# A change to a kernel

A Trainium2 kernel in raw Bass for eight cores. Each change is traced through the code before it is run; then its result is given, and at the end why.

## The inputs

From the reference program:

~~~python
D_MODEL = 1024
BATCH = 16
SEQ = 2048
DEPTH = 2
DEC_BATCH = 8
DEC_SEQ = 32
PAST_LEN = 2048
CHUNK = 64
W_ATTN = D_MODEL // 4
W_CONV = D_MODEL // 4
W_GMLP = D_MODEL // 4
W_POOL = D_MODEL // 4
MIX_WIDTH = W_ATTN + W_CONV + W_GMLP + W_POOL
HEAD_DIM = 64
N_Q_HEADS = W_ATTN // HEAD_DIM
N_KV_HEADS = 2
Q_PER_KV = N_Q_HEADS // N_KV_HEADS
KV_WIDTH = N_KV_HEADS * HEAD_DIM
WINDOW = 128
WINDOW_CHUNKS = WINDOW // CHUNK
ROPE_THETA = 500000.0
ROT_DIM = HEAD_DIM // 4
CONV_WIDTH = 3
GMLP_CHUNK = 128
GMLP_GROUPS = 4
GMLP_GROUP_DIM = W_GMLP // GMLP_GROUPS
POOL_WINDOWS = (2, 4, 8, 16)
POOL_GROUP_DIM = W_POOL // len(POOL_WINDOWS)
POOL_HIST = max(POOL_WINDOWS) - 1
D_FF = 2816
FFN_CONV_WIDTH = 3
NORM_EPS = 1e-6
PROJ_WIDTH = W_ATTN + 2 * KV_WIDTH + 3 * W_CONV + 2 * W_GMLP + W_POOL
kernel_name = 'hybrid_streaming_encoder_step'
def setup_inputs(seed: int = 0) -> dict:
    key = jax.random.key(seed)
    ks = jax.random.split(key, 24)
    f32 = jnp.float32
    def nrm(k, shape, s):
        return jax.random.normal(k, shape, f32) * s
    return {
        'x_prompt': nrm(ks[0], (BATCH, SEQ, D_MODEL), 1.0),
        'x_sample': nrm(ks[1], (DEC_BATCH, DEC_SEQ, D_MODEL), 1.0),
        'cache_attn_k': nrm(ks[2], (DEC_BATCH, DEPTH, WINDOW, N_KV_HEADS, HEAD_DIM), 1.0),
        'cache_attn_v': nrm(ks[3], (DEC_BATCH, DEPTH, WINDOW, N_KV_HEADS, HEAD_DIM), 1.0),
        'state_conv': nrm(ks[4], (DEC_BATCH, DEPTH, CONV_WIDTH - 1, W_CONV), 1.0),
        'state_pool': nrm(ks[5], (DEC_BATCH, DEPTH, POOL_HIST, W_POOL), 1.0),
        'state_ffn_conv': nrm(ks[6], (DEC_BATCH, DEPTH, FFN_CONV_WIDTH - 1, 2 * D_FF), 1.0),
        'g_mix': 1.0 + nrm(ks[7], (DEPTH, D_MODEL), 0.01),
        'w_in': nrm(ks[8], (DEPTH, D_MODEL, PROJ_WIDTH), D_MODEL ** -0.5),
        'attn_sink': nrm(ks[9], (DEPTH, N_Q_HEADS), 0.5),
        'conv_w': nrm(ks[10], (DEPTH, CONV_WIDTH, W_CONV), CONV_WIDTH ** -0.5),
        'gmlp_ln_g': 1.0 + nrm(ks[11], (DEPTH, W_GMLP), 0.01),
        'gmlp_ln_b': nrm(ks[12], (DEPTH, W_GMLP), 0.01),
        'gmlp_w': nrm(ks[13], (DEPTH, GMLP_GROUPS, GMLP_CHUNK, GMLP_CHUNK), GMLP_CHUNK ** -0.5),
        'gmlp_b': nrm(ks[14], (DEPTH, GMLP_GROUPS, GMLP_CHUNK), 0.01),
        'pool_w': nrm(ks[15], (DEPTH, len(POOL_WINDOWS), POOL_GROUP_DIM, POOL_GROUP_DIM), POOL_GROUP_DIM ** -0.5),
        'pool_scale': 1.0 + nrm(ks[16], (DEPTH, W_POOL), 0.01),
        'w_out': nrm(ks[17], (DEPTH, MIX_WIDTH, D_MODEL), MIX_WIDTH ** -0.5),
        'g_ffn': 1.0 + nrm(ks[18], (DEPTH, D_MODEL), 0.01),
        'w_up': nrm(ks[19], (DEPTH, D_MODEL, 2 * D_FF), D_MODEL ** -0.5),
        'ffn_conv_w': nrm(ks[20], (DEPTH, FFN_CONV_WIDTH, 2 * D_FF), FFN_CONV_WIDTH ** -0.5),
        'w_down': nrm(ks[21], (DEPTH, D_FF, D_MODEL), D_FF ** -0.5),
        'g_final': 1.0 + nrm(ks[22], (D_MODEL,), 0.01),
    }
~~~

## The kernel

This version passes the check below. Parts that the changes do not touch are left out, as marked.

~~~python
import numpy as np
from contextlib import ExitStack
import concourse.bass as bass
import concourse.mybir as mybir
from concourse.bass_utils import run_bass_kernel_spmd
F32 = mybir.dt.float32
BF16 = mybir.dt.bfloat16
AF = mybir.ActivationFunctionType
AX = mybir.AxisListType
ALU = mybir.AluOpType
NCORES = 8
D = 1024
# ... lines 13 to 79 left out
        for hf in range(2):
# ... lines 81 to 91 left out
    for hf in range(2):
# ... lines 93 to 124 left out
    def inc(self, *key):
        self.n += self.step
        assert key not in self.val, key
        self.val[key] = self.n
        return self.sem, self.step
    def at(self, *key):
        return self.sem, 1 if self.known is None else self.known[key]
# ... lines 132 to 144 left out
class Part:
    def __init__(self, i, x, m):
        u, l = CHAIN[i]
        self.i, self.x, self.u, self.l, self.sm, self.id = i, x, u, l, x == 1, (i, x)
        sm = self.sm
# ... lines 150 to 158 left out
        self.xT = m["xT"][2 if sm else u % 2]
# ... lines 160 to 179 left out
def final_x(i):
    return 1 if i in (0, 2) else 0
def cast(i):
    return i in (0, 2)
class Engine:
    def __init__(self, e, c):
        self.e, self.c, self.m, self.s = e, c, c.m, c.s
    def piece(self, *a):
        return None
# ... lines 189 to 195 stand in the diff
        for s in range(NST + 2):
            mp = parts[s] if s < NST else []
# ... lines 198 to 203 stand in the diff
                self.slot_down(s, d, mp, fp)
        self.end()
# ... lines 206 to 211 stand in the diff
                self.fin_sq(p, 7)
        if fp:
            if len(fp) > 1 and j:
                self.up(fp[1], j - 1)
            self.f_load(s, j + 3)
            self.up(fp[0], j)
            self.f_store(s, j)
# ... lines 219 to 224 left out
        if op and 1 <= j < 5:
            for c in (2 * j - 2, 2 * j - 1):
                self.fin_store(op[0], c)
                if mp:
                    self.x_load(mp[0], c)
# ... lines 230 to 238 left out
        main, both = mp[0], len(mp) > 1
        if s == 2 and j == 5:
            self.state_mix(mp[1])
        if j < 3:
            self.m_store(s, j)
        for p in mp:
            if 6 <= j < 10:
# ... lines 246 to 253 stand in the diff
            self.norm_hn(main, "M", 2 * (j - 10))
            self.norm_hn(main, "M", 2 * (j - 10) + 1)
        if j == 13 and both:
            self.norm_rs(mp[1], "M")
            for k in range(8):
                self.norm_hn(mp[1], "M", k)
        for p in mp:
            if j == 14:
                self.proj_q(p, 0)
        for p in mp:
            if j == 14:
                self.proj_q(p, 1)
            if j == 15:
                self.proj_k(p)
        if both:
            if j in (17, 19):
                for p in mp:
                    self.conv_h(p, (j - 17) // 2)
                    self.conv_c(p, (j - 17) // 2)
                    self.conv_b(p, (j - 17) // 2)
        else:
            if j in (16, 18):
                self.conv_h(main, (j - 16) // 2)
                self.conv_c(main, (j - 16) // 2)
            if j in (17, 19):
                self.conv_b(main, (j - 17) // 2)
        for p in mp:
            if p.last and j == 20 and not p.sm:
                self.state_save("k", p)
        for p in mp:
            if j in (20, 21):
                self.proj_u(p, j - 20)
        if j == 14:
            self.m_load(s, 3)
        if j == 16:
            self.m_load(s, 4)
        if j == 17:
            self.m_load(s, 5)
        if j == (20 if both else 18):
            self.m_load(s, 6)
        if j == 21:
            self.m_load(s, 7)
        if j in (17, 19, 21):
            self.m_store(s, (j - 11) // 2)
    def slot_down(self, s, d, mp, fp):
        if mp and d == 14:
            self.norm_sum(mp[0], "F", 3)
            for k in range(4 * len(mp) - 4):
                self.norm_sum(mp[1], "F", k)
            for p in mp:
                self.norm_rs(p, "F")
        if mp and d == 15:
            for p in mp:
                self.norm_hn_all(p, "F")
        if mp and 1 <= d < 5:
            self.scores(mp[0], d - 1)
        if mp and 1 <= d < 5:
            self.exps(mp[0], d - 1)
        if fp:
            if d == 0 and len(fp) > 1:
                self.up(fp[1], NJ - 1)
            self.f_load(s, NUT + d + 3)
# ... lines 316 to 319 left out
        if mp and 4 <= d < 8:
            self.back(mp[0], d - 4)
        if fp:
            for p in fp:
                self.down(p, d)
                if p.last and d == 4:
                    self.state_save("f", p)
            self.f_store(s, NUT + d)
        if fp and fp[0].l == 1 and d % 2 and d >= 3:
            for p in fp:
                self.fin_sq(p, (d - 3) // 2)
# ... lines 331 to 339 stand in the diff
            for p in mp:
                self.gelu_u(p)
            for tb in range(4):
                self.value(main, tb)
        if d == 2:
            self.value_rs(main)
        if 3 <= d < 7:
            self.softmax(main, d - 3)
            self.attend(main, d - 3)
        if 2 <= d < 6:
            self.turn(main, d - 2)
        if d == 1:
            self.pool_in(main, 0)
            self.m_store(s, 6)
            if not both:
                self.m_load(s, 8)
                self.m_load(s, 9)
        if d == 2:
            self.pool_in(main, 1)
        if d == 3:
            self.m_store(s, 7)
            if not both:
                self.m_load(s, 10)
        if d == 2:
            self.value_ln(main, 0)
            self.value_ln(main, 1)
# ... lines 366 to 373 stand in the diff
            self.gate(main, 0)
            self.gate(main, 1)
            if both:
                self.pool_in(mp[1], 0)
                self.scores(mp[1], 0)
                self.exps(mp[1], 0)
        if d == 6:
            self.pool_out(main, 0)
            self.gate(main, 2)
            self.gate(main, 3)
            self.pool_mean(main, 1)
            if both:
                self.value(mp[1], 0)
                self.softmax(mp[1], 0)
                self.m_load(s, 8)
                self.m_load(s, 9)
                self.pool_in(mp[1], 1)
        if d == 7:
            self.history(main)
            self.pool_out(main, 1)
            self.out(main, 0)
            if both:
                self.turn(mp[1], 0)
                self.pool_mean(mp[1], 0)
                self.m_load(s, 10)
                self.value_rs(mp[1])
                self.value_ln(mp[1], 0)
        if d == 8:
            if both:
                self.attend(mp[1], 0)
# ... lines 404 to 411 stand in the diff
                self.pool_out(mp[1], 1)
                self.back(mp[1], 0)
                self.out(mp[1], 0)
                self.state_ffn(mp[1])
            for p in mp:
                self.halo(p)
            self.m_store(s, 9)
        for p in mp:
# ... lines 420 to 424 left out
            if d == (4 if p.sm else 1) and p.last:
                self.state_save("c", p)
            if d == (3 if p.x == 0 else 9) and p.last:
                self.state_save("v", p)
            if d == 11 and p.last:
                self.state_save("p", p)
        if 11 <= d < 14:
            self.norm_sum(main, "F", d - 11)
        if 9 <= d < 13:
            self.norm_sq(main, "F", d - 9)
        if d == 10:
            self.m_store(s, 10)
        if d == (10 if both else 9):
            self.m_load(s, 11)
        if d == 13:
            self.m_store(s, 11)
        if 0 <= d - 10 - len(mp) + 1 < 3 and s + 1 < NST:
            self.m_load(s + 1, d - 10 - len(mp) + 1)
        if d == 13 and both:
            for k in range(4):
                self.norm_sq(mp[1], "F", k)
    def norm_hn_all(self, p, kind):
        for k in range(8):
            self.norm_hn(p, kind, k)
class Places(Engine):
    def norm_sq(self, p, kind, k):
        self.c.ring["sq"].add(kind, *p.id, k)
# ... lines 452 to 454 left out
    def value(self, p, tb):
        if p.last and tb == p.nb - 1:
            self.c.ring["stg"].add("v", *p.id)
    def scores(self, p, qb):
        self.c.ring["Pn"].add(*p.id, qb)
        self.c.ring["ast"].add(*p.id, qb)
    def turn(self, p, qb):
        for hh in range(2):
            self.c.ring["PT"].add(*p.id, qb, hh)
    def attend(self, p, qb):
        self.c.ring["On"].add(*p.id, qb)
# ... lines 466 to 471 left out
class TensorE(Engine):
    BANKS = {"nf": [7], "sx": [7], "s": [4, 5, 6]}
    def __init__(self, e, c):
        super().__init__(e, c)
        self.freed = [()] * 8
        self.count = {"up": 0, "dn": 0, "nf": 0, "m": 0, "sx": 0, "s": 0}
        self.mixer = [4, 5, 6, 7]
    def bank(self, kind, key, *freed_by):
        ring = self.mixer if kind == "m" else self.pairs if kind == "up" else self.pairs[0:2] if kind == "dn" else self.BANKS[kind]
        b = ring[self.count[kind] % len(ring)]
        self.count[kind] += 1
        for sem, v in self.freed[b]:
            self.e.wait_ge(sem, v)
        self.freed[b] = freed_by
        self.c.bank[key] = b
        return self.m["ps"][b]
    def start(self, s, mp, fp):
# ... lines 489 to 501 stand in the diff
        e.wait_ge(*s.pool_norm.at(kind, *p.id, k))
        e.matmul(b[:, 0:p.n], lhsT=self.m["ones"][:, :], rhs=self.c.ring["sq"].buf(kind, *p.id, k)[:, 0:p.n], start=k == 0, stop=k == 3).then_inc(*s.pe_norm.inc(kind, *p.id, k))
    def proj(self, p, name, block, freed, split=False):
        e, n = self.e, p.n
        e.wait_ge(*self.c.m_landed(p.i, block // 2))
        wt = self.c.m_tile(p.i, block // 2)
        b = self.bank("m", (name,) + p.id, freed)
        if not split:
            e.wait_ge(*self.s.dve_norm.at("M", *p.id, 7))
        for k in range(8):
            if split:
                e.wait_ge(*self.s.dve_norm.at("M", *p.id, k))
# ... lines 514 to 516 left out
    def proj_q(self, p, X):
        self.proj(p, "Q%d" % X, X, self.s.dve_mix.at("Q%d" % X, "shuf", *p.id), split=X == 0)
    def proj_k(self, p):
        self.proj(p, "K", 2, self.s.dve_mix.at("K", "shuf", *p.id))
    def conv_h(self, p, hf):
        self.proj(p, "H%d" % hf, 3 + 3 * hf, self.s.act_mix.at("H", hf, *p.id))
    def conv_c(self, p, hf):
        self.proj(p, "C%d" % hf, 4 + 3 * hf, self.s.dve_mix.at("C", hf, *p.id))
    def conv_b(self, p, hf):
        self.proj(p, "B%d" % hf, 5 + 3 * hf, self.s.dve_mix.at("B", hf, *p.id))
    def proj_u(self, p, hf):
        self.proj(p, "U%d" % hf, 9 + hf, self.s.act_mix.at("U", hf, *p.id))
    def value(self, p, tb):
        e, s, nt = self.e, self.s, p.nt
        e.wait_ge(*self.c.m_landed(p.i, 5))
        e.wait_ge(*self.c.m_landed(p.i, 6))
# ... lines 533 to 536 left out
        b = self.bank("m", ("V",) + p.id + (tb,), *freed)
        for k in (0, 2, 1, 3, 4, 5, 6, 7):
            h = p.hnM[:, k, tb * 128:tb * 128 + nt]
            if k == 2:
                e.matmul(b[0:nt, 0:256], lhsT=h, rhs=wa[:, 1792:2048], start=False, stop=False)
                e.matmul(b[0:nt, 256:384], lhsT=h, rhs=wb[:, 0:128], start=False, stop=False)
                continue
# ... lines 544 to 546 left out
    def gate(self, p, tb):
        e, s, m, nt, l = self.e, self.s, self.m, p.nt, p.l
        b = self.bank("m", ("G",) + p.id + (tb,), s.dve_mix.at("G", *p.id, tb))
# ... lines 550 to 562 left out
    def pool_in(self, p, hf):
        self.proj(p, "P%d" % hf, 14 + hf, self.s.act_mix.at("P", hf, *p.id))
    def pool_out(self, p, hf):
        e, s = self.e, self.s
        if p.i == 0 and p.x == 0 and hf == 0:
            e.wait_ge(*s.ld_cast.at("wpb"))
        b = self.bank("m", ("W", hf) + p.id, s.act_mix.at("W", hf, *p.id))
        e.wait_ge(*s.dve_mix.at("pooled", hf, *p.id))
        o = (p.l * 2 + hf) * 128
        e.matmul(b[:, 0:p.n], lhsT=self.m["wpb"][:, o:o + 128], rhs=p.pooled[hf][:, 0:p.n], start=True, stop=True).then_inc(*s.pe_mix.inc("W", hf, *p.id))
    def scores(self, p, qb):
        e, s, nq = self.e, self.s, 2 * p.qw
        wins = p.windows(qb)
        if qb == 0:
            e.wait_ge(*(s.act_mix if p.last else s.dve_mix).at("K", "k", *p.id))
            if p.sm:
                e.wait_ge(*s.ld_state.at("k", p.l))
            if not p.sm and p.same and not p.first:
                e.wait_ge(*s.act_mix.at("khist", *p.same))
        for hh in range(2):
            r = slice(hh * 64, (hh + 1) * 64)
            b = self.bank("s", ("S",) + p.id + (qb, hh), s.act_mix.at("S", *p.id, qb, hh))
# ... lines 585 to 589 left out
    def turn(self, p, qb):
# ... lines 591 to 594 left out
        for hh in range(2):
            b = self.bank("m", ("T",) + p.id + (qb, hh), s.act_mix.at("T", *p.id, qb, hh))
# ... lines 597 to 603 left out
    def attend(self, p, qb):
# ... lines 605 to 608 left out
        if p.sm:
            e.wait_ge(*s.ld_state.at("v", p.l))
# ... lines 611 to 620 left out
    def back(self, p, qb):
        e, s, nq = self.e, self.s, 2 * p.qw
        b = self.bank("m", ("OT",) + p.id + (qb,), s.dve_mix.at("O", *p.id, qb))
        ov = b[:, 0:256].rearrange("p (e q) -> p e q", e=2)
        on = self.c.ring["On"].buf(*p.id, qb)
        e.wait_ge(*s.dve_mix.at("On", *p.id, qb))
        for eo in p.eos:
            ins = e.matmul(ov[:, eo, 0:nq], lhsT=on[0:nq, eo].rearrange("p h d -> p (h d)"), rhs=self.m["identb"][0:nq, 0:nq], start=True, stop=True)
        ins.then_inc(*s.pe_mix.inc("OT", *p.id, qb))
    def out(self, p, c):
# ... lines 631 to 633 left out
        e.wait_ge(*self.c.m_landed(p.i, 8 + c // 2))
# ... lines 635 to 646 left out
    def up(self, p, j):
# ... lines 648 to 652 left out
        if p.sm:
            if j == 0:
                e.wait_ge(*s.dve_norm.at("F", *p.id, 7))
# ... lines 656 to 664 left out
    def up_first(self, p, wt):
        e, s, n = self.e, self.s, p.n
        b = [self.bank("up", ("up",) + p.id + (0, h), s.dve_ffn.at("halo", *p.id, 0, h)) for h in range(2)]
        for k in range(8):
            e.wait_ge(*s.dve_norm.at("F", *p.id, k))
# ... lines 670 to 678 left out
    def down_part(self, p, d, k0, k1):
# ... lines 680 to 685 left out
        b = self.m["ps"][self.c.bank[("dn",) + p.id + (c,)]]
# ... lines 687 to 691 left out
    def fin_sum(self, p):
        e, s = self.e, self.s
        b = self.bank("m", ("norm", "Y") + p.id, s.dve_fin.at("y", *p.id, 7))
        e.wait_ge(*s.pool_fin.at("acc", *p.id, 7))
        e.matmul(b[:, 0:p.n], lhsT=self.m["ones"][:, :], rhs=self.c.ring["sq"].buf("Y", *p.id, 0)[:, 0:p.n], start=True, stop=True).then_inc(*s.pe_norm.inc("Y", *p.id, 0))
class ScalarE(Engine):
    def act(self, out, in_, func, **kw):
        return self.e.activation(out=out, in_=in_, func=func, **kw)
    def ps(self, *key):
        return self.m["ps"][self.c.bank[key]]
# ... lines 702 to 704 left out
    def norm_sq(self, p, kind, k):
        e, s, n = self.e, self.s, p.n
        hn = p.hnM if kind == "M" else p.hnF
        hv = hn[:].bitcast(F32)
        if k == 0 and p.prev:
            if kind == "M":
# ... lines 711 to 715 left out
        if k == 0 and kind == "M" and self.c.fin_in(p):
            e.wait_ge(*s.pool_fin.at("acc", *self.c.fin_in(p), 7))
        for z in range(2):
            i, c = 2 * (k % 2) + z, 2 * k + z
            if kind == "F":
# ... lines 721 to 723 left out
            else:
                e.wait_ge(*self.c.x_landed(p, c))
            v = hv[:, 2 * i:2 * i + 2, :].rearrange("p a b -> p (a b)")
            self.act(v[:, 0:n], p.xT[:, c, 0:n], AF.Square).then_inc(*s.act_norm.inc("sq", kind, *p.id, c))
    def norm_rs(self, p, kind):
        e, s, n = self.e, self.s, p.n
        b = self.ps("norm", kind, *p.id)
        if p.i == 0 and p.x == 0 and kind == "M":
            e.wait_ge(*s.ld_const.at("colt"))
        e.wait_ge(*s.pe_norm.at(kind, *p.id, 3))
        self.act(b[:, 0:n], b[:, 0:n], AF.Ln, bias=self.m["colt"][:, C_EPS:C_EPS + 1], scale=1.0 / D).then_inc(*s.act_norm.inc("ln", kind, *p.id))
        e.wait_ge(*s.act_norm.at("ln", kind, *p.id))
        self.act(b[:, 0:n], b[:, 0:n], AF.Exp, scale=-0.5).then_inc(*s.act_norm.inc("rs", kind, *p.id))
    def proj_k(self, p):
        if p.last:
            e, s = self.e, self.s
            e.wait_ge(*s.dve_mix.at("K", "sum", *p.id))
            if p.same:
                self.k_free(p)
            self.act(p.kT[:, 128:128 + p.n], self.m["SC"][2][:, 0:p.n], AF.Copy).then_inc(*s.act_mix.inc("K", "k", *p.id))
# ... lines 744 to 748 left out
    def conv_h(self, p, hf):
        e, s = self.e, self.s
        e.wait_ge(*s.pe_mix.at("H%d" % hf, *p.id))
        before = self.c.conv_before(p, hf)
        if before:
            e.wait_ge(*s.dve_mix.at("C", before[0], *before[1]))
        self.act(self.m["SC"][3][:, 0:p.n], self.ps("H%d" % hf, *p.id)[:, 0:p.n], AF.Copy).then_inc(*s.act_mix.inc("H", hf, *p.id))
    def gelu_u(self, p):
        e, s = self.e, self.s
        if p.prev:
            e.wait_ge(*s.dve_mix.at("G", *p.prev, p.nb - 1))
        for hf in range(2):
            e.wait_ge(*s.pe_mix.at("U%d" % hf, *p.id))
            self.act(p.ubuf[:, hf, 0:p.n], self.ps("U%d" % hf, *p.id)[:, 0:p.n], AF.Gelu_apprx_tanh).then_inc(*s.act_mix.inc("U", hf, *p.id))
    def value(self, p, tb):
# ... lines 764 to 777 left out
    def value_rs(self, p):
        e, s, nt, nb = self.e, self.s, p.nt, p.nb
        lnr = self.m["lnr"]
        e.wait_ge(*s.dve_mix.at("mv", *p.id, nb - 1))
        self.act(lnr[0:nt, 0:nb], self.m["mv"][0:nt, 0:nb, 1], AF.Ln, bias=self.m["colt"][0:nt, C_EPS:C_EPS + 1], scale=1.0).then_inc(*s.act_mix.inc("lnl", *p.id))
        e.wait_ge(*s.act_mix.at("lnl", *p.id))
        self.act(lnr[0:nt, 0:nb], lnr[0:nt, 0:nb], AF.Exp, scale=-0.5).then_inc(*s.act_mix.inc("lnr", *p.id))
# ... lines 785 to 791 stand in the diff
    def pool_out(self, p, hf):
        e, s = self.e, self.s
        e.wait_ge(*s.pe_mix.at("W", hf, *p.id))
        if hf == 0 and p.prev:
            e.wait_ge(*s.pe_mix.at("wo", *p.prev, 7))
        k = p.col(C_PSC, hf)
        self.act(p.mixT[:, 6 + hf, 0:p.n], self.ps("W", hf, *p.id)[:, 0:p.n], AF.Identity, scale=self.m["colt"][:, k:k + 1]).then_inc(*s.act_mix.inc("W", hf, *p.id))
    def exps(self, p, qb):
# ... lines 800 to 816 left out
    def turn(self, p, qb):
# ... lines 818 to 833 left out
    def history(self, p):
        if not p.last:
            self.e.wait_ge(*self.s.pe_mix.at("S", *p.id, 3, 1))
            self.act(p.kT[:, 0:128], p.kT[:, p.n:p.n + 128], AF.Copy).then_inc(*self.s.act_mix.inc("khist", *p.id))
# ... lines 838 to 856 left out
    def up_tail(self, p, j):
# ... lines 858 to 863 left out
        else:
            e.wait_ge(*s.pool_ffn.at("halo", *p.id, j))
        self.act(c[:, 0, 0:n], c[:, 0, 0:n], AF.Silu).then_inc(*s.act_ffn.inc("silu", *p.id, j))
    def fin_sq(self, p, c):
# ... lines 868 to 873 left out
        self.act(self.c.fin_part(p, c % 2), p.xT[:, c, 0:p.n], AF.Square, scale=D ** -0.5).then_inc(*s.act_fin.inc("sq", *p.id, c))
    def fin_rs(self, p):
        e, s, n = self.e, self.s, p.n
        b = self.ps("norm", "Y", *p.id)
# ... lines 878 to 881 left out
class VectorE(Engine):
    def ps(self, *key):
        return self.m["ps"][self.c.bank[key]]
# ... lines 885 to 887 left out
    def setup(self):
# ... lines 889 to 892 left out
        e.wait_ge(*s.ld_const.at("colt"))
        sv = m["colt"][:, C_IND:C_IND + 16].rearrange("p (a b) -> p a b", b=2)
        e.tensor_scalar(out=sv[:, :, 1], in0=sv[:, :, 0], scalar1=-1.0, scalar2=None, op0=ALU.mult).then_inc(*s.dve_mix.inc("sinkneg"))
    def halo(self, p):
# ... lines 897 to 903 left out
        if p.sm:
            e.wait_ge(*s.ld_state.at("f", p.l))
        else:
            e.wait_ge(*s.dve_ffn.at("halo", *p.same, NJ - 1, 1))
# ... lines 908 to 912 left out
    def norm_hn(self, p, kind, c):
        e, s, m, n = self.e, self.s, self.m, p.n
        hn = p.hnM if kind == "M" else p.hnF
        k = p.col(C_GMIX if kind == "M" else C_GFFN, c)
        if c == 0:
            e.wait_ge(*s.act_norm.at("rs", kind, *p.id))
        e.scalar_tensor_tensor(out=hn[:, c, 0:n], in0=p.xT[:, c, 0:n], scalar=m["colt"][:, k:k + 1], in1=self.ps("norm", kind, *p.id)[:, 0:n], op0=ALU.mult, op1=ALU.mult).then_inc(*s.dve_norm.inc(kind, *p.id, c))
# ... lines 920 to 935 left out
    def proj_q(self, p, X):
        e, s = self.e, self.s
        if X == 0:
            if p.sm:
                e.wait_ge(*s.ld_const.at("tss"))
# ... lines 941 to 945 left out
            if p.i > 0:
                e.wait_ge(*s.pool_mix.at("win", 1, p.i - 1, final_x(p.i - 1), "end"))
        dst = p.qab[:, 0, X * 32:X * 32 + 32] if p.sm else p.qab[:, 0:p.n // 64, X * 64:X * 64 + 64]
        self.rope(p, "Q%d" % X, dst, True).then_inc(*s.dve_mix.inc("Q%d" % X, "q", *p.id))
    def proj_k(self, p):
        e, s, n = self.e, self.s, p.n
        if not p.last:
# ... lines 953 to 956 left out
            self.rope(p, "K", p.kT[:, 128:128 + n], False).then_inc(*s.dve_mix.inc("K", "k", *p.id))
        else:
            if p.i > 0:
                e.wait_ge(*s.dve_mix.at("pooled", 1, p.i - 1, final_x(p.i - 1)))
            if p.x and self.c.part(p.i, 0).last:
                e.wait_ge(*s.pe_mix.at("K", *p.id))
                e.wait_ge(*s.act_mix.at("K", "k", p.i, 0))
            self.rope(p, "K", self.m["SC"][2][:, 0:n], False).then_inc(*s.dve_mix.inc("K", "sum", *p.id))
    def conv_c(self, p, hf):
# ... lines 966 to 970 left out
        if hf == 0 and p.x == 0 and p.i > 0:
            e.wait_ge(*s.pool_mix.at("win", 1, p.i - 1, final_x(p.i - 1), "end"))
        if p.sm:
            e.wait_ge(*s.ld_state.at("c", p.l))
            e.tensor_copy(out=pp[:, hf, 13:15], in_=m["sst"][:, 0:4].rearrange("p (t h) -> p h t", h=2)[:, hf]).then_inc(*s.dve_mix.inc("chalo", *key))
# ... lines 976 to 991 left out
        e.tensor_copy(out=tail, in_=pp[:, hf, 13 + n:15 + n]).then_inc(*s.dve_mix.inc("ctail", *key))
    def conv_b(self, p, hf):
        e, s, n = self.e, self.s, p.n
        if hf == 0 and p.prev:
            e.wait_ge(*s.pe_mix.at("wo", *p.prev, 7))
        e.wait_ge(*s.pe_mix.at("B%d" % hf, *p.id))
        e.wait_ge(*s.dve_mix.at("c0", hf, *p.id))
        e.tensor_tensor(out=p.mixT[:, 2 + hf, 0:n], in0=self.ps("B%d" % hf, *p.id)[:, 0:n], in1=self.m["SC"][4][:, 0:n], op=ALU.mult).then_inc(*s.dve_mix.inc("B", hf, *p.id))
    def value(self, p, tb):
# ... lines 1001 to 1012 left out
    def value_rs(self, p):
        if p.i == 0 and p.x == 0:
            self.e.wait_ge(*self.s.ld_cast.at("wmT"))
            wq = self.m["wmT"][64:128, :].rearrange("p (g t) -> p g t", t=128)
            self.e.memset(wq[:, :, 0:64], 0.0).then_inc(*self.s.dve_mix.inc("wq"))
    def value_ln(self, p, tb):
        e, s, m, nt = self.e, self.s, self.m, p.nt
        e.wait_ge(*s.act_mix.at("lnr", *p.id))
        gv = m["gv"][0:nt, tb, :]
        e.tensor_scalar(out=gv, in0=gv, scalar1=m["mv"][0:nt, tb, 0:1], scalar2=m["lnr"][0:nt, tb:tb + 1], op0=ALU.subtract, op1=ALU.mult).then_inc(*s.dve_mix.inc("ln", *p.id, tb))
        if p.sm:
            lnb = m["bct"][0:nt, (p.l * 2 + 1) * 256:(p.l * 2 + 2) * 256]
            e.wait_ge(*s.pool_mix.at("lng", *p.id, tb))
            e.tensor_tensor(out=gv, in0=gv, in1=lnb, op=ALU.add).then_inc(*s.dve_mix.inc("lnb", *p.id, tb))
    def gate(self, p, tb):
        e, s, nt = self.e, self.s, p.nt
        if tb == 0 and p.prev:
            e.wait_ge(*s.pe_mix.at("wo", *p.prev, 7))
        e.wait_ge(*s.pe_mix.at("G", *p.id, tb))
        e.wait_ge(*s.act_mix.at("U", 1, *p.id))
        i0 = self.ps("G", *p.id, tb)[:, 0:256].rearrange("p (g t) -> p g t", g=2)[:, :, 0:nt]
        t = slice(tb * 128, tb * 128 + nt)
        e.tensor_tensor(out=p.mixT[:, 4:6, t], in0=i0, in1=p.ubuf[:, :, t], op=ALU.mult).then_inc(*s.dve_mix.inc("G", *p.id, tb))
    def pool_in(self, p, hf):
        e, s, m, n = self.e, self.s, self.m, p.n
        pp, key = m["pp"], (hf,) + p.id
        if p.x:
            e.wait_ge(*s.pool_mix.at("win", hf, p.i, 0, "end"))
        if p.sm:
            e.tensor_copy(out=pp[:, hf, 0:15], in_=m["sst"][:, 4:34].rearrange("p (t h) -> p h t", h=2)[:, hf]).then_inc(*s.dve_mix.inc("phist", *key))
# ... lines 1043 to 1046 left out
    def pool_mean(self, p, hf):
# ... lines 1048 to 1058 left out
        e.wait_ge(*s.pool_mix.at("win", *key, "end"))
# ... lines 1060 to 1065 left out
    def scores(self, p, qb):
# ... lines 1067 to 1086 left out
    def softmax(self, p, qb):
        e, s, nq, ne = self.e, self.s, 2 * p.qw, len(p.eos)
        st = self.c.ring["ast"].buf(*p.id, qb)
        e.wait_ge(*s.act_mix.at("S", *p.id, qb, 1))
        e.tensor_tensor(out=st[0:nq, :, 0:ne, 3], in0=st[0:nq, :, 0:ne, 2], in1=st[0:nq, :, 0:ne, 0], op=ALU.add).then_inc(*s.dve_mix.inc("den", *p.id, qb))
        e.wait_ge(*s.dve_mix.at("den", *p.id, qb))
        e.reciprocal(out=st[0:nq, :, 0:ne, 3], in_=st[0:nq, :, 0:ne, 3]).then_inc(*s.dve_mix.inc("inv", *p.id, qb))
    def attend(self, p, qb):
# ... lines 1095 to 1104 left out
    def back(self, p, qb):
# ... lines 1106 to 1116 left out
    def history(self, p):
        if not p.last:
            e, s = self.e, self.s
            e.wait_ge(*s.act_mix.at("Vc", *p.id, 3))
            e.tensor_copy(out=p.vt[:, 0, :], in_=p.vt[:, p.n // 128, :]).then_inc(*s.dve_mix.inc("vhist", *p.id))
    def out(self, p, c):
        e, s, n = self.e, self.s, p.n
        e.wait_ge(*s.pe_mix.at("wo", *p.id, c))
        e.tensor_tensor(out=p.xT[:, c, 0:n], in0=self.ps("wo", *p.id, c)[:, 0:n], in1=p.xT[:, c, 0:n], op=ALU.add).then_inc(*s.dve_x.inc("wo", *p.id, c))
    def up(self, p, j):
# ... lines 1127 to 1144 left out
        e.tensor_copy(out=p.fh[:, :, 0, j], in_=b0[:, n - 2:n]).then_inc(*s.dve_ffn.inc("halo", *p.id, j, 0))
        e.tensor_copy(out=p.fh[:, :, 1, j], in_=b1[:, n - 2:n]).then_inc(*s.dve_ffn.inc("halo", *p.id, j, 1))
# ... lines 1147 to 1149 left out
    def down(self, p, d):
        if d % 2:
            e, s, n, c = self.e, self.s, p.n, d // 2
            e.wait_ge(*s.pe_ffn.at("dn", *p.id, d))
            e.tensor_tensor(out=p.xT[:, c, 0:n], in0=self.ps("dn", *p.id, c)[:, 0:n], in1=p.xT[:, c, 0:n], op=ALU.add).then_inc(*s.dve_x.inc("dn", *p.id, c))
    def fin_y(self, p, c):
# ... lines 1156 to 1165 left out
        e.scalar_tensor_tensor(out=out, in0=p.xT[:, c, 0:n], scalar=m["colt"][:, C_GFIN + c:C_GFIN + c + 1], in1=self.ps("norm", "Y", *p.id)[:, 0:n], op0=ALU.mult, op1=ALU.mult).then_inc(*s.dve_fin.inc("y", *p.id, c))
class GpSimd(Engine):
# ... lines 1168 to 1190 left out
    def whole(self):
        if self.last and self.last[1][0] == "win" and self.last[1][-1] == "end":
            self.settle()
    def setup(self):
        e, s, m, c = self.e, self.s, self.m, self.c
# ... lines 1196 to 1205 stand in the diff
            self.m_cast(0, k)
        self.state_load(0)
    def state_load(self, l):
# ... lines 1209 to 1212 left out
        e.dma_start(out=m["kTs"][:, 0:128], in_=d["st_k"][l]).then_inc(*s.ld_state.inc("k", l))
        e.dma_start(out=m["vtms"][:, 0, :], in_=d["st_v"][l]).then_inc(*s.ld_state.inc("v", l))
# ... lines 1215 to 1221 left out
    def m_load(self, i, k):
        if cast(i) and i:
            self.m_cast(i, k)
    def f_load(self, s, t):
        c = self.c
        s, t = (s + 1, t - NFT) if t >= NFT else (s, t)
        if s > NST or not cast(s - 1):
            return
        for w in c.f_free(s, t):
            self.e.wait_ge(*w)
        l = CHAIN[s - 1][1]
        src, n = (c.d["wu"][l * NUT + t], 2048) if t < NUT else (c.d["wd"][l * NDT + t - NUT], HK * 128)
        self.e.dma_start(out=c.f_tile(s, t)[:, 0:n], in_=src).then_inc(*c.f_sig(s, t).inc("f", s, t))
    def norm_sq(self, p, kind, k):
        e, s, n = self.e, self.s, p.n
        ring = self.c.ring["sq"]
        hv = (p.hnM if kind == "M" else p.hnF)[:].bitcast(F32)
# ... lines 1239 to 1244 left out
    def value_ln(self, p, tb):
# ... lines 1246 to 1249 left out
        if p.i == 0:
            e.wait_ge(*s.ld_const.at("bct"))
# ... lines 1252 to 1259 left out
    def pool_in(self, p, hf):
# ... lines 1261 to 1266 left out
        if hf == 0:
            if p.x:
                e.wait_ge(*s.dve_mix.at("pooled", 0, p.i, 0))
                e.wait_ge(*s.pool_mix.at("win", 1, p.i, 0, "end"))
            else:
                kx = (p.i, final_x(p.i))
                e.wait_ge(*s.dve_mix.at("K", "sum" if self.c.part(*kx).last else "k", *kx))
                if p.i > 0:
                    e.wait_ge(*s.pool_mix.at("win", 1, p.i - 1, final_x(p.i - 1), "end"))
# ... lines 1276 to 1280 left out
            self.add(SC[0][HI, 3:W], s2[HI, 3:W], s2[HI, 1:W - 2]).then_inc(*self.done(s.pool_mix, "win", *key, "end"))
        else:
            if p.x:
                e.wait_ge(*s.dve_mix.at("pooled", 1, p.i, 0))
            else:
                e.wait_ge(*s.dve_mix.at("B", 1, p.i, final_x(p.i)))
                for kx in [(p.i, x) for x in range(final_x(p.i) + 1) if self.c.part(p.i, x).last]:
                    e.wait_ge(*s.st_state["k"].at(*kx))
                    e.wait_ge(*s.act_mix.at("K", "k", *kx))
            e.wait_ge(*s.pool_mix.at("win", 0, *p.id, "end"))
# ... lines 1291 to 1299 left out
            self.add(SC[2][HI, 15:W], s8[HI, 15:W], s8[HI, 7:W - 8]).then_inc(*self.done(s.pool_mix, "win", *key, "end"))
    def up(self, p, j):
# ... lines 1302 to 1308 left out
        if not p.first and not p.sm:
            if j == 0:
                e.wait_ge(*s.dve_ffn.at("hcon", *p.id))
            self.add(c[:, :, 0:2], c[:, :, 0:2], p.hcon[:, :, j, :]).then_inc(*self.done(s.pool_ffn, "halo", *p.id, j))
            e.wait_ge(*s.pool_ffn.at("halo", *p.id, j))
# ... lines 1314 to 1327 left out
        self.add(p.act[:, j, 0:n], c[:, 0, 0:n], c[:, 1, 0:n], ALU.mult).then_inc(*self.done(s.pool_ffn, "act", *p.id, j))
class SyncE(Engine):
    STATE = {"k": "k", "v": "v", "c": "conv", "p": "pool", "f": "ffn"}
    def setup(self):
# ... lines 1332 to 1341 stand in the diff
            self.e.wait_ge(*self.s.dve_fin.at("y", p.i - 2, 0, k))
        self.e.dma_start(out=p.xT[:, k, :], in_=c.d["x_p"][p.b][p.t0 // U][:, k, :]).then_inc(*self.s.ld_x[p.u % 2][k].inc(p.u, k))
    def tables(self, p):
        e, s, m, c = self.e, self.s, self.m, self.c
        if p.i > 0:
            e.wait_ge(*s.dve_mix.at("K", "sin", p.i - 1, 0))
        for z, t in enumerate((m["tabc"], m["tabs"])):
            e.dma_start(out=t[:, :], in_=c.d["tab_p"][z][:, p.t0:p.t0 + U]).then_inc(*s.ld_tab[z].inc(p.i))
# ... lines 1350 to 1355 stand in the diff
        e.dma_start(out=m["sst"][:], in_=d["st_c"][1]).then_inc(*s.ld_state.inc("c", 1))
        e.wait_ge(*s.st_state["f"].at(0, 1))
        e.dma_start(out=m["fhalos"][:].rearrange("p t h j -> p (t h j)"), in_=d["st_f"][1]).then_inc(*s.ld_state.inc("f", 1))
# ... lines 1359 to 1364 stand in the diff
        e, s, m, d = self.e, self.s, self.m, self.c.d
        dst = d["o_s" + self.STATE[kind]][0][p.l] if p.sm else d["o_p" + self.STATE[kind]][p.b][p.l]
        if kind == "v":
            ring = self.c.ring["stg"]
# ... lines 1369 to 1373 left out
        if kind == "k":
            e.wait_ge(*s.dve_mix.at("K", "sum", *p.id))
            src = m["SC"][2][:, p.n - (DEC_SEQ if p.sm else 128):p.n]
        elif kind == "f":
            e.wait_ge(*s.dve_ffn.at("halo", *p.id, NJ - 1, 1))
            src = p.fh[:].rearrange("p t h j -> p (t h j)")
        elif kind == "c":
            e.wait_ge(*s.dve_mix.at("ctail", 1, *p.id))
# ... lines 1382 to 1386 left out
    def value_ln(self, p, tb):
        if p.sm:
            self.e.wait_ge(*self.s.dve_mix.at("lnb", *p.id, tb))
            self.e.dma_start(out=self.c.d["o_sgv"][0][p.l], in_=self.m["gv"][0:p.nt, 0, :]).then_inc(*self.s.st_gv.inc(*p.id))
    def m_load(self, i, k):
        c = self.c
        if cast(i):
            return
        for w in c.m_free(i, k):
# ... lines 1396 to 1401 stand in the diff
            return
        self.e.wait_ge(*c.m_landed(i, k))
        self.e.dma_start(out=c.d["im_m"][CHAIN[i][1] * NMT + k], in_=c.m_tile(i, k)[:, :]).then_inc(*c.m_st(i, k).inc("m", i, k))
    def f_load(self, s, t):
# ... lines 1406 to 1415 left out
    def f_store(self, s, t):
# ... lines 1417 to 1431 left out
    def end(self):
# ... lines 1433 to 1439 left out
class Context:
    def __init__(self, m, d, s):
        self.m, self.d, self.s, self.bank = m, d, s, {}
        self.parts = [[Part(i, x, m) for x in range(final_x(i) + 1)] for i in range(NST)]
# ... lines 1444 to 1449 left out
    def part(self, i, x):
        return self.parts[i][x]
    def x_landed(self, p, k):
        return self.s.ld_const.at("xs") if p.sm else self.s.ld_x[p.u % 2][k].at(p.u, k)
    def fin_part(self, p, z):
        hv = self.parts[0][p.x].hnM[:].bitcast(F32)
# ... lines 1456 to 1477 left out
    def m_landed(self, i, k):
        return self.m_sig(i, k).at("m", i, k)
# ... lines 1480 to 1482 left out
    def m_done(self, i, k):
        s, y = self.s, (i, final_x(i))
# ... lines 1485 to 1488 left out
        return s.pe_mix.at({0: "Q1", 1: "H0", 2: "B0", 3: "C1", 4: "U0", 7: "P1"}[k], *y)
# ... lines 1490 to 1492 left out
        before = self.mring[self.mat[i, k] - 3]
# ... lines 1494 to 1505 left out
    def f_free(self, s, t):
        kind, i, k = self.fring[self.fat["f", s, t] - 4]
        if kind == "m":
            return [self.m_done(i, k), self.m_st(i, k).at("m", i, k)]
        y = (i - 1, final_x(i - 1))
# ... lines 1511 to 1523 stand in the diff
            return 0, (p.i, final_x(p.i))
        return (1, (p.i - 1, final_x(p.i - 1))) if p.i else None
    def fin_in(self, p):
        if p.i >= 2 and CHAIN[p.i - 2][1] == 1:
            return (p.i - 2, 0)
        return None
    def last_before(self, p):
        ids = [q.id for both in self.parts for q in both if q.last]
# ... lines 1532 to 1535 left out
    def gv_before(self, p):
        if p.x:
            return (p.i, 0)
        return (p.i - 1, final_x(p.i - 1)) if p.i else None
def emit(known):
    nc = bass.Bass("TRN2", target_bir_lowering=False)
    def din(name, shape):
        return nc.dram_tensor(name, list(shape), F32, kind="ExternalInput").ap()
    def dout(name, shape):
        return nc.dram_tensor(name, list(shape), F32, kind="ExternalOutput").ap()
    d = {}
    for name, key, shape in (("x_p", "x_p", (2, SEQ // U, 128, 8, U)), ("x_s", "x_s", (128, 8, DEC_SEQ)), ("st_k", "st_k", (DEPTH, 128, 128)), ("st_v", "st_v", (DEPTH, 128, 128)),
                             ("st_c", "st_c", (DEPTH, 128, 34)), ("st_f", "st_f", (DEPTH, 128, 88)),
# ... lines 1549 to 1558 left out
    with ExitStack() as es:
# ... lines 1560 to 1565 left out
        m = {
            "xT": ring("xT", 2, (128, 8, U)) + [sb("xTs", (128, 8, DEC_SEQ))],
# ... lines 1568 to 1600 left out
            "sst": sb("sst", (128, 34)),
# ... lines 1602 to 1631 left out
        s.dve_mix, s.dve_ffn, s.dve_norm, s.dve_fin, s.dve_state, s.dve_x = (signal(n) for n in ("dvemix", "dveffn", "dvenorm", "dvefin", "dvestate", "dvex"))
# ... lines 1633 to 1641 left out
        s.ld_const, s.ld_cast, s.ld_state = Each(signal, "ldconst"), Each(signal, "ldcast"), Each(signal, "ldstate")
# ... lines 1643 to 1655 left out
    def inc(self, *key):
        return self.of[key if len(key) > 1 else key[0]].inc(*key)
    def at(self, *key):
        return self.of[key if len(key) > 1 else key[0]].at(*key)
# ... lines 1660 to 1702 left out
~~~

## The check

Each version is built for the chip and then run in the instruction-level simulator with its race detector on. The run must end, and the outputs must be finite and agree with the reference within bounds. A version can fail by a data race, a semaphore race, a deadlock, NaN or inf, wrong values, a read of memory that it has not written, or a refusal by the build. The simulator fills memory that was never written with NaN and refuses most reads of bytes that still belong to an earlier tile. The race detector takes semaphore waits and drains, with what follows from them, as order. Queue order serves between TensorE's matmuls and transposes, except in the row-tile case below; on another engine it does not order a compute instruction's write after an earlier compute instruction's read, whatever the distance. It also counts as data races, when nothing orders them, two engines on one PSUM bank and 32-partition quadrant, reads included; two matmuls from different row tiles of one tiling mode into one bank and quadrant; and two Pool instructions in which different Q7 cores both read or both write the same 16 partitions, the cores being counted from each operand's start partition. A wait on an engine's compute instruction covers its earlier compute instructions. Most reads of SBUF or PSUM bytes last written under another tensor's name are refused, padding included.

## Change 1, to the kernel above

~~~diff
--- before.py
+++ after.py
@@ -189,7 +189,7 @@
     setup = fin_sq = fin_sum = fin_rs = fin_y = fin_store = x_load = state_mix = state_ffn = state_save = norm_sq = norm_sum = norm_rs = norm_hn = tables = piece
     proj_q = proj_k = conv_h = conv_c = conv_b = proj_u = gelu_u = value = value_rs = value_ln = gate = pool_in = pool_mean = pool_out = piece
     scores = exps = softmax = turn = attend = back = history = out = up = up_tail = halo = down_first = down = piece
-    first_tiles = m_load = f_load = f_store = m_store = end = piece
+    opening_stores = first_tiles = m_load = f_load = f_store = m_store = end = piece
     def program(self):
         parts = self.c.parts
         self.setup()
@@ -198,6 +198,9 @@
             fp = parts[s - 1] if 1 <= s <= NST else []
             op = parts[s - 2] if s >= 2 and CHAIN[s - 2][1] == 1 else []
             self.start(s, mp, fp)
+            if s == 0:
+                self.opening(mp)
+                continue
             for j in range(NJ):
                 self.slot_up(s, j, mp, fp, op)
             for d in range(NDT):
@@ -206,6 +209,134 @@
     def start(self, s, mp, fp):
         if mp:
             self.tables(mp[0])
+    def opening(self, mp):
+        main, samp = mp
+        for k in range(4):
+            self.norm_sq(main, "M", k)
+            self.norm_sum(main, "M", k)
+        self.norm_rs(main, "M")
+        self.first_tiles()
+        for k in range(8):
+            self.norm_hn(main, "M", k)
+        self.proj_q(main, 0)
+        self.proj_q(main, 1)
+        self.proj_k(main)
+        self.conv(main, 0)
+        self.scores(main, 0)
+        self.exps(main, 0)
+        self.conv(main, 1)
+        self.scores(main, 1)
+        self.exps(main, 1)
+        for k in range(4):
+            self.norm_sq(samp, "M", k)
+            self.norm_sum(samp, "M", k)
+        self.norm_rs(samp, "M")
+        self.proj_u(main, 0)
+        self.proj_u(main, 1)
+        self.softmax(main, 0)
+        self.turn(main, 0)
+        self.scores(main, 2)
+        self.exps(main, 2)
+        for k in range(8):
+            self.norm_hn(samp, "M", k)
+        self.softmax(main, 1)
+        self.turn(main, 1)
+        self.proj_q(samp, 0)
+        self.proj_q(samp, 1)
+        self.proj_k(samp)
+        self.state_save("k", samp)
+        for tb in range(4):
+            self.value(main, tb)
+        self.gelu_u(main)
+        self.attend(main, 0)
+        self.scores(main, 3)
+        self.exps(main, 3)
+        self.conv(samp, 0)
+        self.attend(main, 1)
+        self.softmax(main, 2)
+        self.turn(main, 2)
+        self.back(main, 0)
+        self.conv(samp, 1)
+        self.value_rs(main)
+        self.pool_in(main, 0)
+        self.pool_in(main, 1)
+        self.back(main, 1)
+        self.softmax(main, 3)
+        self.turn(main, 3)
+        self.attend(main, 2)
+        for tb in range(4):
+            self.value_ln(main, tb)
+        self.attend(main, 3)
+        self.back(main, 2)
+        self.proj_u(samp, 0)
+        self.proj_u(samp, 1)
+        self.gelu_u(samp)
+        self.state_save("c", samp)
+        self.history(main)
+        self.pool_mean(main, 0)
+        self.back(main, 3)
+        self.scores(samp, 0)
+        self.exps(samp, 0)
+        self.pool_out(main, 0)
+        for tb in range(4):
+            self.gate(main, tb)
+        self.pool_mean(main, 1)
+        self.value(samp, 0)
+        self.softmax(samp, 0)
+        self.opening_stores()
+        self.f_load(1, 0)
+        self.f_load(1, 1)
+        self.f_load(1, 2)
+        self.pool_in(samp, 0)
+        self.pool_out(main, 1)
+        self.out(main, 0)
+        self.turn(samp, 0)
+        self.pool_in(samp, 1)
+        self.out(main, 1)
+        self.norm_sq(main, "F", 0)
+        self.pool_mean(samp, 0)
+        self.value_rs(samp)
+        self.value_ln(samp, 0)
+        self.out(main, 2)
+        self.attend(samp, 0)
+        self.pool_mean(samp, 1)
+        self.pool_out(samp, 0)
+        self.out(main, 3)
+        self.norm_sq(main, "F", 1)
+        self.norm_sum(main, "F", 0)
+        self.gate(samp, 0)
+        self.pool_out(samp, 1)
+        self.back(samp, 0)
+        self.out(main, 4)
+        self.out(main, 5)
+        self.norm_sq(main, "F", 2)
+        self.norm_sum(main, "F", 1)
+        for c in range(4):
+            self.out(samp, c)
+        self.out(main, 6)
+        self.out(main, 7)
+        self.norm_sq(main, "F", 3)
+        self.norm_sum(main, "F", 2)
+        for c in range(4, 8):
+            self.out(samp, c)
+        self.norm_sum(main, "F", 3)
+        self.norm_rs(main, "F")
+        for p in mp:
+            self.halo(p)
+        self.norm_hn_all(main, "F")
+        for k in range(4):
+            self.norm_sq(samp, "F", k)
+            self.norm_sum(samp, "F", k)
+        self.norm_rs(samp, "F")
+        self.norm_hn_all(samp, "F")
+        for k in range(3):
+            self.m_load(1, k)
+        self.state_save("v", samp)
+        self.state_save("p", samp)
+    def conv(self, p, hf):
+        self.conv_h(p, hf)
+        self.conv_c(p, hf)
+        self.conv_b(p, hf)
     def slot_up(self, s, j, mp, fp, op):
         if j == 0:
             for p in op:
@@ -246,8 +377,6 @@
                 self.norm_sum(p, "M", j - 6)
             if 4 <= j < 8:
                 self.norm_sq(p, "M", j - 4)
-        if s == 0 and j == 8:
-            self.first_tiles()
         if j == 9:
             self.norm_rs(main, "M")
         if 10 <= j < 14:
@@ -331,9 +460,6 @@
         if not mp:
             return
         main, both = mp[0], len(mp) > 1
-        if s == 0 and d == 8:
-            for c in range(8):
-                self.x_load(self.c.parts[1][0], c)
         if d == 0:
             if both:
                 self.state_save("k", mp[1])
@@ -366,8 +492,6 @@
         if d == 3:
             self.value_ln(main, 2)
             self.value_ln(main, 3)
-        if s == 0 and d in (2, 4):
-            self.f_load(1, d // 2 - 1)
         if d == 4:
             self.pool_mean(main, 0)
         if d == 5:
@@ -404,8 +528,6 @@
                 self.pool_mean(mp[1], 1)
                 self.pool_out(mp[1], 0)
             self.m_store(s, 8)
-            if s == 0:
-                self.f_load(1, 2)
         if d == 9:
             if both:
                 self.gate(mp[1], 0)
@@ -489,13 +611,16 @@
         self.pairs = [2, 3, 0, 1] if s % 2 else [0, 1, 2, 3]
         self.mixer = [4, 5, 6] if s in (1, 3) else [4, 5, 6, 7]
         super().start(s, mp, fp)
+    def opening(self, mp):
+        self.mixer = [0, 1, 2, 3]
+        super().opening(mp)
     def slot_down(self, s, d, mp, fp):
         self.mixer = [4, 5, 6, 7] + self.pairs[2:4] if d < 1 else self.pairs[2:4] + [7] if d < 5 else self.pairs[2:4] + [7, 4, 5, 6] if d < 7 else self.pairs[2:4] + [4, 5, 6]
         super().slot_down(s, d, mp, fp)
     def norm_sum(self, p, kind, k):
         e, s = self.e, self.s
         if k == 0:
-            self.bank("m" if kind == "M" or p.sm else "nf", ("norm", kind) + p.id, s.dve_norm.at(kind, *p.id, 7))
+            self.bank("nf" if kind == "F" and not p.sm else "s" if kind == "F" and p.i == 0 else "m", ("norm", kind) + p.id, s.dve_norm.at(kind, *p.id, 7))
         b = self.m["ps"][self.c.bank[("norm", kind) + p.id]]
         if p.i == 0 and k == 0:
             e.wait_ge(*s.dve_mix.at("ones"))
@@ -785,7 +910,7 @@
     def pool_in(self, p, hf):
         e, s = self.e, self.s
         e.wait_ge(*s.pe_mix.at("P%d" % hf, *p.id))
-        e.wait_ge(*s.dve_mix.at("ctail", hf, *p.id))
+        e.wait_ge(*s.dve_mix.at("ctail", hf, p.i, final_x(p.i)))
         if p.x:
             e.wait_ge(*s.dve_mix.at("pooled", hf, p.i, 0))
         self.act(self.m["pp"][:, hf, 15:15 + p.n], self.ps("P%d" % hf, *p.id)[:, 0:p.n], AF.Copy).then_inc(*s.act_mix.inc("P", hf, *p.id))
@@ -1196,10 +1321,9 @@
         e.wait_ge(*c.x_landed(c.parts[0][0], 3))
         for k in range(3):
             self.m_cast(0, k)
-        e.wait_ge(*c.x_landed(c.parts[0][0], 7))
+    def first_tiles(self):
         for k in range(3, 7):
             self.m_cast(0, k)
-    def first_tiles(self):
         for name in ("identb", "wmT", "bsr", "wpb"):
             self.e.dma_start(out=self.m[name][:], in_=self.c.d[name]).then_inc(*self.s.ld_cast.inc(name))
         for k in range(7, NMT):
@@ -1332,10 +1456,7 @@
         e, s, m, c = self.e, self.s, self.m, self.c
         for k in range(8):
             self.x_load(c.parts[0][0], k)
-        e.wait_ge(*c.x_landed(c.parts[0][0], 7))
         e.dma_start(out=m["colt"][:], in_=c.d["colt"]).then_inc(*s.ld_const.inc("colt"))
-        e.dma_start(out=m["xT"][2][:], in_=c.d["x_s"]).then_inc(*s.ld_const.inc("xs"))
-        e.dma_start(out=m["sst"][:], in_=c.d["st_c"][0]).then_inc(*s.ld_state.inc("c", 0))
     def x_load(self, p, k):
         c = self.c
         if p.u >= 2:
@@ -1350,6 +1471,8 @@
         if p.i == 0:
             for name, src in (("tsc", c.d["tab_s"][0]), ("tss", c.d["tab_s"][1])):
                 e.dma_start(out=m[name][:], in_=src).then_inc(*s.ld_const.inc(name))
+            e.dma_start(out=m["xT"][2][:], in_=c.d["x_s"]).then_inc(*s.ld_const.inc("xs"))
+            e.dma_start(out=m["sst"][:], in_=c.d["st_c"][0]).then_inc(*s.ld_state.inc("c", 0))
     def state_mix(self, p):
         e, s, m, d = self.e, self.s, self.m, self.c.d
         e.wait_ge(*s.dve_mix.at("phist", 1, 0, 1))
@@ -1359,6 +1482,7 @@
     def proj_k(self, p):
         e, s, c = self.e, self.s, self.c
         if p.i == 0 and p.x == 0:
+            e.wait_ge(*c.m_landed(0, 6))
             e.dma_start(out=self.m["bct"][:], in_=c.d["bc"]).then_inc(*s.ld_const.inc("bct"))
             e.dma_start(out=self.m["fhalos"][:].rearrange("p t h j -> p (t h j)"), in_=c.d["st_f"][0]).then_inc(*s.ld_state.inc("f", 0))
     def state_save(self, kind, p):
@@ -1396,6 +1520,13 @@
             self.e.wait_ge(*w)
         self.e.wait_ge(*c.m_stored(i, k))
         self.e.dma_start(out=c.m_tile(i, k)[:, :], in_=c.d["im_m"][CHAIN[i][1] * NMT + k]).then_inc(*c.m_sig(i, k).inc("m", i, k))
+    def opening_stores(self):
+        c = self.c
+        self.e.wait_ge(*c.m_landed(0, 11))
+        for k in (3, 4, 5, 0, 1, 2, 6, 7, 8, 9, 10, 11):
+            self.m_store(0, k)
+        for k in range(8):
+            self.x_load(c.parts[1][0], k)
     def m_store(self, i, k):
         c = self.c
         if not cast(i):
@@ -1511,13 +1642,15 @@
         done = self.s.pe_ffn.at("up", *y, k, 1) if k < NUT else self.s.pe_ffn.at("dn", *y, k - NUT)
         return [done] + ([self.f_st(i, k).at("f", i, k)] if cast(i - 1) else [])
     def rope_before(self, name, p):
-        order = [(n, q) for n in ("Q0", "Q1", "K") for q in self.parts[p.i]]
+        order = [(n, q) for n in ("Q0", "Q1", "K") for q in self.parts[p.i]] if p.i else [(n, q) for q in self.parts[0] for n in ("Q0", "Q1", "K")]
         at = order.index((name, p))
         if at == 0:
             return None
         n, q = order[at - 1]
         return (n, ("sum" if q.last else "k") if n == "K" else "q") + q.id
     def conv_before(self, p, hf):
+        if p.i == 0:
+            return (0, p.id) if hf else (1, (0, 0)) if p.x else None
         if p.x:
             return hf, (p.i, 0)
         if hf:
~~~

### Trace

1. Hunks in order.
- `Engine` gains the names `opening_stores` (a no-op `piece` by default) and `opening`. At `s == 0`, `opening(mp)` replaces every `slot_up`/`slot_down` call.
- `opening` fixes one call order for all engines over main (0,0) and samp (0,1). It also adds a `conv` helper.
- The old `s == 0` calls of `first_tiles`, `x_load` of part (1,0), and `f_load(1, 0..2)` leave the slots.
- `TensorE.opening` sets `mixer = [0, 1, 2, 3]`. `norm_sum` picks kind `"nf"`, `"s"` or `"m"`.
- `ScalarE.pool_in` waits on the `ctail` of `final_x(p.i)`, which guards `pp`.
- GpSimd: casts 3 to 6 move from `setup` into `first_tiles`, and one wait on x chunk 7 goes.
- Sync: the `x_s` and `sst` loads move to `tables`; `proj_k` gains `m_landed(0, 6)`; `opening_stores` is added.
- `rope_before` and `conv_before` get an order for i = 0.

2. Do the moved input loads still precede their readers? `x_s` signals `ld_const "xs"`, and samp's `norm_sq` waits on `x_landed(p, c)`, which is that signal. `sst` signals `ld_state "c"`, and `conv_c` on samp waits `s.ld_state.at("c", p.l)`. `tables` runs from `start`, ahead of `opening`. Both reads are covered.

3. Does removing the two waits on x chunk 7 lose an order? The DMAs that followed them write `colt`, `xT[2]`, `sst` and weight tiles, none of which is an x chunk. Main's `norm_sq` waits per chunk for its own data. The waits only paced traffic. The Sync wait on `m_landed(0, 6)` depends on GpSimd's `first_tiles`, which follows `norm_sq(main)` and needs x and norm work placed ahead of it. That chain has no way back to Sync's `proj_k`.

4. `SC[3]` with one conv at a time: `conv_before` gives None for main hf 0, (0, (0,0)) for main hf 1, (1, (0,0)) for samp hf 0, and (0, (0,1)) for samp hf 1. The issue order is main 0, main 1, samp 0, samp 1, so each waits for the `C` just before it. `rope_before` gives Q0, Q1, K of main and then of samp, as issued. Whether rope scratch overlaps conv scratch lies in left-out lines.

5. `pp`: samp's conv precedes main's `pool_in`. ScalarE's write at `pp[:, hf, 15:...]` waits `dve_mix.at("ctail", hf, 0, 1)`, and samp's `conv_c` comes earlier on VectorE. Waiting on that instruction covers main's earlier `ctail` as well.

6. TensorE banks in the opening. Kind `"m"` takes `ring[count % 4]` from [0, 1, 2, 3], and each new holder waits for the earlier holder's `freed_by`. By hand, count: bank:
- 0: norm M main, bank 0. 1: Q0, 1. 2: Q1, 2. 3: K, 3.
- 4: H0, 0. 5: C0, 1. 6: B0, 2.
- Scores 0 take kind `"s"`, banks 4 and 5.
- 7: H1, 3. 8: C1, 0. 9: B1, 1. Scores 1 take 6 and 4.
- 10: norm M samp, bank 2. It is freed by `s.dve_norm.at("M", 0, 1, 7)`.
- 11: U0, 3. 12: U1, 0.
- 13: T(main, 0, 0), bank 1. 14: T(main, 0, 1), bank 2.

Counts 4 to 13 wait for these releases:
- H0 waits for main's last `norm_hn`.
- C0 and B0 wait for the Q0 and Q1 shuffles, and H1 for the K shuffle.
- C1 waits for `act_mix H 0`, B1 for `dve_mix C 0`, and norm samp for `dve_mix B 0`.
- U0 waits for `H 1`, U1 for `C 1`, and T(0,0) for `B 1`.

All of these are releases by work placed earlier in the order.

7. What must happen before T(main, 0, 1) may start? Its `bank` call runs `self.e.wait_ge(sem, v)` for `freed[2]`, that is, samp's `norm_hn` with c = 7. The opening places `self.turn(main, 0)` first, then `self.scores(main, 2)`, then `self.exps(main, 2)`, and only then `for k in range(8): self.norm_hn(samp, "M", k)`. TensorE therefore waits for VectorE work that the common order places later.

8. A wait on later work deadlocks only if VectorE needs something TensorE has yet to issue. Between `softmax(main, 0)` and `norm_hn(samp, ...)`, VectorE has `scores(main, 2)`. TensorE issues the S(main, 2, hh) matmuls after `turn(main, 0)`. The VectorE body of `scores` is in left-out lines, so its role has to come from printed ones. `exps` is ScalarE's and releases S through `act_mix.at("S", ...)`. `softmax` adds `st[..., 2]` and `st[..., 0]` into the denominator, and `setup` prepares the negated sink `sinkneg`. The maximum over the scores, which the exponent needs, is then the natural content of VectorE's `scores`, since ScalarE's printed functions have no maximum. That content reads S from PSUM and needs a wait on `pe_mix S`.

9. The cycle is then: TensorE at T(main, 0, 1) waits for `dve_norm M (0,1) 7`. VectorE cannot reach it before finishing `scores(main, 2)`, because its queue is strict FIFO. `scores(main, 2)` waits for matmuls queued behind T(main, 0, 1). TensorE matmuls start in program order, and the Trainium skill's reorder window ("TensorE: Matmul & The Clock Gate") pulls only LDWEIGHTS ahead, so nothing skips the blocked wait.

10. Can the count be off? The conflict depends only on distance: norm samp, U0, U1, T0, T1 are five consecutive `"m"` takings, and the ring has four banks. Any starting count gives T1 the bank of norm samp. `norm_sum` for samp kind `"M"` falls to the last branch, `"m"`. The loop `for hh in range(2)` in `turn` takes one bank per half. `proj_u` takes one each. Neither `norm_rs` nor `softmax` takes one on TensorE. The distance stands.

11. Remaining places, briefly. The samp F norm takes kind `"s"`, whose earlier holder is a score bank released by ScalarE. `opening_stores` needs `m_landed(0, 11)`, cast by GpSimd in `first_tiles`, well before. Its `x_load` of part (1,0) targets `xT[1]`, with `p.u >= 2` false. These come after the blocked point and cannot be reached.

12. Weighing: the bank cycle holds on every schedule and is met early in the opening, with no race or bad value ahead of it in the printed lines. The one inferred link is that VectorE's `scores` waits for the S matmuls. The forecast is a deadlock between TensorE at the second transpose bank of `turn(main, 0)` and VectorE at `scores(main, 2)`.

Verdict before the run: it deadlocks (chance of passing: 6 in 100).

### Result

The version deadlocked.

~~~text
DeadlockException: Deadlock detected!
simulate(): machine quiescent with 5 timeline(s) still parked — deadlock:
  Core 0: PE waits for DVE, DVE waits for PE.
  Core 0: PE is stuck at I-205 (EventSemaphore, just before kernel.py:727): dvenorm (Sem109) is 8 and must be >= 16. DVE I-26160 (TensorScalarPtr, kernel.py:1044) would add 1, but comes 7 instructions after I-26153, where DVE is stuck; 279 more instructions would add to it.
  Core 0: DVE is stuck at I-26153 (EventSemaphore, just before kernel.py:1203): pemix (Sem100) is 16 and must be >= 18. PE I-208 (Matmult, kernel.py:727) would add 1, but comes 3 instructions after I-205, where PE is stuck; 925 more instructions would add to it.
  Core 0: ACT is stuck at I-19785 (EventSemaphore, just before kernel.py:824): pemix (Sem100) is 16 and must be >= 17. PE I-208 (Matmult, kernel.py:727) would add 1, but comes 3 instructions after I-205, where PE is stuck; 925 more instructions would add to it.
  Core 0: SP is stuck at I-38248 (EventSemaphore, just before kernel.py:1510): dvemix (Sem107) is 36 and must be >= 52. DVE I-26156 (TensorReduce, kernel.py:1203) would add 1, but comes 3 instructions after I-26153, where DVE is stuck; 1234 more instructions would add to it.
  Core 0: PL is stuck at I-33659 (EventSemaphore, just after kernel.py:1308): actmix (Sem103) is 11 and must be >= 40. ACT I-19786 (Activation, kernel.py:824) would add 1, but comes 1 instruction after I-19785, where ACT is stuck; 714 more instructions would add to it.
~~~

## Trying a fix

Steps 7 and 9 found it: PE awaits dvenorm 16, samp's `norm_hn` 7; DVE awaits pemix 18, S(main, 2, 0). The releasing `norm_hn` must precede `turn(main, 0)`. The same slip follows: T(main, 1) takes U's banks before `gelu_u(main)`, and K's bank then needs T(main, 1).

~~~diff
--- before.py
+++ after.py
@@ -234,12 +234,12 @@
         self.proj_u(main, 0)
         self.proj_u(main, 1)
+        self.gelu_u(main)
+        for k in range(8):
+            self.norm_hn(samp, "M", k)
         self.softmax(main, 0)
         self.turn(main, 0)
         self.scores(main, 2)
         self.exps(main, 2)
-        for k in range(8):
-            self.norm_hn(samp, "M", k)
         self.softmax(main, 1)
-        self.turn(main, 1)
         self.proj_q(samp, 0)
         self.proj_q(samp, 1)
@@ -248,6 +248,6 @@
         for tb in range(4):
             self.value(main, tb)
-        self.gelu_u(main)
         self.attend(main, 0)
+        self.turn(main, 1)
         self.scores(main, 3)
         self.exps(main, 3)
~~~

Samp's norm bank and both U banks are now released before the four-bank ring returns to them; every later printed holder is released at its own place. `turn(main, 1)` follows `attend(main, 0)`, as in `slot_down`, so a PT ring of two buffers, likely possible, cannot block K's bank. The left-out ring sizes, scratch overlaps and `attend` bank could still hide a race or a second deadlock in the new opening, which no run has yet passed. Chance of passing: 64 in 100.

The patched version passed the check.

The pass confirms that this order ends without a deadlock or race in the simulator; it was not run on a chip. No hunk ran alone, and `turn(main, 1)` after `attend(main, 0)` is a guess at left-out ring sizes. `turn(main, 3)` still precedes `attend(main, 2)`. TensorE gives up the placing of that turn ahead of samp's projections. "every later printed holder is released at its own place" is false: `gelu_u(samp)` and `norm_hn_all` release later.

## Why change 1 failed

The bank ring decides the case: `self.e.wait_ge(sem, v)` in `bank` holds TensorE until the earlier holder's release, so that release may not depend on matmuls queued behind the wait.

Before the change, `slot_up` ran samp's `norm_hn` at `j == 13`, right after its `norm_rs` and before the projections of `j == 14`. `gelu_u` ran at d = 0, ahead of the turns from d = 2.

The second cycle is read from the code, as no run stopped there. With the first cured alone, T(main, 1, 0) and T(main, 1, 1) are takings 15 and 16, on the banks of U0 and U1. Their release is ScalarE's `gelu_u(main)`, which the change placed after ScalarE's own `turn(main, 1)`.

A chip would hang too: the Trainium skill's page "TensorE: Matmul & The Clock Gate" lets only LDWEIGHTS be pulled ahead while matmuls stay in program order, and the VectorE queue is strict FIFO.

The trace in hindsight. The forecast was right, and by the right cause. Steps 6, 7 and 10 decided it, and they hold. Step 8 inferred from printed lines, with the body of VectorE's `scores` left out, that it waits for the S matmuls; the `TensorReduce` behind VectorE's wait bears that out. The trace stopped its bank count at the first cycle and did not reach the U banks under `turn(main, 1)`. Step 11's `xT[1]` and `p.u >= 2` false rest on `CHAIN`, which is not printed. Step 4 left rope against conv scratch open. The failing run stopped before both were settled; the patched version ran past them and passed the check.

To carry over. When engine calls are reordered over a rotating set of PSUM banks, list each taking with its bank and check that the release of the earlier holder stands, on its own engine, before anything that needs matmuls queued behind the new taking. Carry the list past the first cycle, since it can hide another.
